# A change to a kernel

A Trainium2 kernel in raw Bass. Each change is traced through the code before it is run; then its result is given, and at the end why.

## The inputs

From the reference program:

~~~python
D_MODEL = 1024
BATCH = 1
SEQ = 512
DEPTH = 4
DEC_BATCH = 1
DEC_SEQ = 64
PAST_LEN = 256
CHUNK = 64
N_MIXERS = 3
N_SB = (DEPTH + 2) // 3
N_CONV = (DEPTH + 1) // 3
N_GLA = DEPTH // 3
SB_HEADS = 16
SB_HEAD_DIM = D_MODEL // SB_HEADS
SB_Q_BLOCK = 128
CONV_WIDTH = 3
GLA_HEADS = 4
GLA_KEY_DIM = D_MODEL // 2
GLA_VALUE_DIM = D_MODEL
GLA_DK = GLA_KEY_DIM // GLA_HEADS
GLA_DV = GLA_VALUE_DIM // GLA_HEADS
GLA_GATE_RANK = 16
GLA_GATE_NORMALIZER = 16.0
GLA_IN_DIM = 2 * GLA_KEY_DIM + 2 * GLA_VALUE_DIM + GLA_GATE_RANK
MLP_HIDDEN = 4 * D_MODEL
NORM_EPS = 1e-6
kernel_name = 'hybrid_stickbreak_shortconv_gla_stream_step'
_drawn_inputs = setup_inputs
def setup_inputs(seed: int = 0) -> dict:
    key = jax.random.key(seed)
    ks = jax.random.split(key, 24)
    f32 = jnp.float32
    def nrm(k, shape, scale=1.0):
        return jax.random.normal(k, shape, f32) * scale
    def w(k, shape, fan_in):
        return jax.random.normal(k, shape, f32) * (fan_in ** -0.5)
    def gain(k, shape):
        return 1.0 + 0.1 * jax.random.normal(k, shape, f32)
    return {
        'x_prompt': nrm(ks[0], (BATCH, SEQ, D_MODEL)),
        'x_sample': nrm(ks[1], (DEC_BATCH, DEC_SEQ, D_MODEL)),
        'cache_sb_k': nrm(ks[2], (N_SB, DEC_BATCH, PAST_LEN, SB_HEADS, SB_HEAD_DIM)),
        'cache_sb_v': nrm(ks[3], (N_SB, DEC_BATCH, PAST_LEN, SB_HEADS, SB_HEAD_DIM)),
        'state_conv': nrm(ks[4], (N_CONV, DEC_BATCH, CONV_WIDTH - 1, D_MODEL)),
        'state_gla': nrm(ks[5], (N_GLA, DEC_BATCH, GLA_HEADS, GLA_DK, GLA_DV), 0.5),
        'norm_mix': gain(ks[6], (DEPTH, D_MODEL)),
        'norm_mlp': gain(ks[7], (DEPTH, D_MODEL)),
        'sb_w_qkv': w(ks[8], (N_SB, D_MODEL, 3 * D_MODEL), D_MODEL),
        'sb_w_o': w(ks[9], (N_SB, D_MODEL, D_MODEL), D_MODEL),
        'conv_w_in': w(ks[10], (N_CONV, D_MODEL, 3 * D_MODEL), D_MODEL),
        'conv_w': w(ks[11], (N_CONV, CONV_WIDTH, D_MODEL), CONV_WIDTH),
        'conv_w_out': w(ks[12], (N_CONV, D_MODEL, D_MODEL), D_MODEL),
        'gla_w_in': w(ks[13], (N_GLA, D_MODEL, GLA_IN_DIM), D_MODEL),
        'gla_w_gk2': w(ks[14], (N_GLA, GLA_GATE_RANK, GLA_KEY_DIM), GLA_GATE_RANK),
        'gla_b_gk': nrm(ks[15], (N_GLA, GLA_KEY_DIM), 0.1),
        'gla_norm': gain(ks[16], (N_GLA, GLA_DV)),
        'gla_w_o': w(ks[17], (N_GLA, GLA_VALUE_DIM, D_MODEL), GLA_VALUE_DIM),
        'mlp_w_up': w(ks[18], (DEPTH, D_MODEL, MLP_HIDDEN), D_MODEL),
        'mlp_w_down': w(ks[19], (DEPTH, MLP_HIDDEN, D_MODEL), MLP_HIDDEN),
        'norm_final': gain(ks[20], (D_MODEL,)),
    }
def setup_inputs(seed=0):
    import zlib
    import numpy as np
    out = dict(_drawn_inputs(seed))
    spreads = {}
    factors = {}
    for name, (base, spread) in spreads.items():
        noise = np.random.default_rng([zlib.crc32(name.encode()), seed]).standard_normal(out[name].shape)
        drawn = base * np.exp(spread * noise) if base else spread * noise
        out[name] = __import__('jax').numpy.asarray(drawn.astype(out[name].dtype))
    for name, factor in factors.items():
        out[name] = (out[name] * factor).astype(out[name].dtype)
    return out
~~~

## The kernel

This version passes the check below. Parts that the changes do not touch are left out, as marked.

~~~python
from contextlib import ExitStack
import concourse.bass as bass
from concourse import mybir
F32 = mybir.dt.float32
F32R = mybir.dt.float32r
BF16 = mybir.dt.bfloat16
U8 = mybir.dt.uint8
ALU = mybir.AluOpType
ACT = mybir.ActivationFunctionType
P = 128
EPS = 1e-6
CLAMP = 2.0 ** 62
MASKED = -1e30
TRI = 8.0
D = 1024
KC = D // P
TP = 512
TS = 64
T = TP + TS
HALF = T // 2
NT = 5
SLAB = 256
HEADS = 16
HD = 64
PAST = 256
IN_SLABS = 3 * D // SLAB
OUT_SLABS = D // SLAB
GROUPS = 4
LAYER_SLABS = IN_SLABS + OUT_SLABS + GROUPS * 2 * OUT_SLABS
SLABS = 4 * LAYER_SLABS
# ... lines 31 to 38 stand in the diff
GH = 4
GDK, GDV = 128, 256
GT = GH * T
TB_X, TB_VEC = 0, 9
# ... lines 43 to 47 left out
def trunk(nc, x_prompt, x_sample, cache_sb_k, cache_sb_v, state_conv, state_gla, norm_mix, norm_mlp, sb_w_qkv, sb_w_o,
          conv_w_in, conv_w, conv_w_out, gla_w_in, gla_w_gk2, gla_b_gk, gla_norm, gla_w_o, mlp_w_up, mlp_w_down,
          norm_final, y_prompt, y_sample, sb_k_p, sb_v_p, sb_k_s, sb_v_s, conv_p, conv_s, gla_p, gla_s):
    with ExitStack() as ctx:
        def sb(name, shape, dt):
            return ctx.enter_context(nc.sbuf_tensor(name, shape, dt))
        def sem(name):
            return ctx.enter_context(nc.semaphore(name))
        def passing(name, shape, dt):
# ... lines 57 to 73 stand in the diff
        dec = sb("dec", [P, GH, NT], F32)
        rt, rt_m, rt_l = (sb(n, [P, NT], F32) for n in ("rt", "rt_m", "rt_l"))
        e2 = sb("e2", [P, 2 * 580], F32)
# ... lines 77 to 84 stand in the diff
        ahi = sb("ahi", [P, KC, T], F32R)
        alo = sb("alo", [P, KC, T], F32R)
        stg = passing("stg", [P, 9216], F32)
        rankw = passing("rankw", [P, 2, KC, P], F32R)
        hhi = sb("hhi", [P, KC, T], F32R)
        hlo = sb("hlo", [P, KC, T], F32R)
        duo = [ctx.enter_context(nc.psum_tensor(f"bank{i}", [P, D], F32)) for i in range(4)]
        bank = [duo[i // 2][:, 512 * (i % 2):512 * (i % 2) + 512] for i in range(8)]
        def flat(a, b):
            return big[:, a:b, :].rearrange("p c t -> p (c t)")
# ... lines 95 to 97 left out
        slab_in = [sem("slab_in0"), sem("slab_in1")]
        w_hi = sem("w_hi")
        w_lo = sem("w_lo")
        chunk_done = sem("chunk_done")
        acc_free = sem("acc_free")
        sq_ready, ssq_add, xg_hi, xg_ready = sem("sq_ready"), sem("ssq_add"), sem("xg_hi"), sem("xg_ready")
        norm_sum, norm_v, norm_a = sem("norm_sum"), sem("norm_v"), sem("norm_a")
        hid_sq, hid_hi, hid_ready = sem("hid_sq"), sem("hid_hi"), sem("hid_ready")
        mix_hi, mix_ready = sem("mix_hi"), sem("mix_ready")
        x_in = [sem(f"x_in{i}") for i in range(NT)]
        vec_in, const_ready, pool_step = sem("vec_in"), sem("const_ready"), sem("pool_step")
# ... lines 109 to 116 stand in the diff
        rank_hi, rank_lo, rank_mm, gkl_ready, gk_mm, reset_ready = (sem(n) for n in
                                                                    ("rank_hi", "rank_lo", "rank_mm", "gkl_ready",
                                                                     "gk_mm", "reset_ready"))
        gate_n, gate_e, gate_c, gate_l, gate_m, gate_sum = (sem(n) for n in ("gate_n", "gate_e", "gate_c", "gate_l",
                                                                             "gate_m", "gate_sum"))
        og_e, og_c, og_l, og_m, og_s, og_g = (sem(n) for n in ("og_e", "og_c", "og_l", "og_m", "og_s", "og_g"))
        vt_tp, vt_v, vt_a = sem("vt_tp"), sem("vt_v"), sem("vt_a")
        kd_diff, kq_exp, qi_ready, kd_ready = (sem(n) for n in ("kd_diff", "kq_exp", "qi_ready",
                                                                          "kd_ready"))
        gl_mm, gl_cp = sem("gl_mm"), sem("gl_cp")
        lv_l, lv_r, lv_e, lv_q, lv_k = sem("lv_l"), sem("lv_r"), sem("lv_e"), sem("lv_q"), sem("lv_k")
        o_mm, s_mm, s_new = sem("o_mm"), sem("s_mm"), sem("s_new")
        o_sq, o_ms, o_ln, o_rs, o_sc, ot_mm, o_gated, o_hi = (sem(n) for n in ("o_sq", "o_ms", "o_ln", "o_rs", "o_sc", "ot_mm",
                                                                              "o_gated", "o_hi"))
        stored = sem("stored")
        tails_ready, tails_tp, tails_out = sem("tails_ready"), sem("tails_tp"), sem("tails_out")
        kv_stored = sem("kv_stored")
        y_ev, y_tp, y_raw, y_v, y_a, y_stored = (sem(n) for n in ("y_ev", "y_tp", "y_raw", "y_v", "y_a", "y_stored"))
# ... lines 135 to 137 left out
        mix_out = [cols(sb_w_o[0]), cols(conv_w_out[0]), cols(gla_w_o[0]), cols(sb_w_o[1])]
        def slabs(eng, count, body, peeled=0):
            for s in range(peeled):
                body(s, s % 2)
            if peeled < count:
                with eng.Fori(0, (count - peeled) // 2) as i:
                    for u in range(2):
                        body(2 * i + (peeled + u), u)
        CK = stg[:, 7168:9216].rearrange("p (j f) -> p j f", j=2)
        VT = mixs[:, 0:5120].rearrange("p (t f) -> p t f", t=NT)
# ... lines 148 to 172 stand in the diff
        def heads(t):
            return t.rearrange("p (h t) -> p h t", h=GH)
        def states(t):
            return t.rearrange("p (h e) -> p h e", h=GH)
        SS, SP_ = states(mixs[:, 5120:6144]), [states(mixs[:, 6144 + D * i:7168 + D * i]) for i in range(2)]
        Cs = stg[:, 0:GT]
        att = stg[:, GT:GT + 2048].rearrange("p (h t) -> p h t", h=GH)
        ats = stg[0:TS, GT + 2048:2 * GT].rearrange("p (h t) -> p h t", h=GH)
        LV = [stg[:, (2 + i) * GT:(3 + i) * GT] for i in range(2)]
# ... lines 182 to 188 left out
        O = big[:, 8:16, :]
        OT = [mixs[:, 8192:9216], e2[:, 0:D]]
# ... lines 191 to 218 left out
        def _(sp):
            for t in range(NT):
                src = x_prompt[0, t * P:(t + 1) * P, :] if t < 4 else x_sample[0]
                n = P if t < 4 else TS
                sp.dma_start(flat(0, 9)[0:n, t * D:(t + 1) * D], src).then_inc(x_in[t], 16)
# ... lines 224 to 233 stand in the diff
                    for i, of in enumerate((0, 2 * D, D)):
                        load(base + OUT_SLABS * i, mix_in[layer][:, :, of:of + D], OUT_SLABS)
                elif layer == 1:
                    for s in range(IN_SLABS):
                        col = P * in_chunk(layer, s, 0)
                        sp.wait_ge(w_lo, base + s + 1)
# ... lines 240 to 246 stand in the diff
                    load(b + OUT_SLABS, cols(mlp_w_down[layer][g * D:(g + 1) * D, :]), OUT_SLABS)
            for t in range(NT):
                dst, n = (y_prompt[0, t * P:(t + 1) * P, :], P) if t < 4 else (y_sample[0], TS)
                sp.wait_ge(y_v, t + 2)
                sp.wait_ge(y_a, t + 1)
                sp.dma_start(dst, VT[0:n, t, :]).then_inc(y_stored, 16)
            sp.wait_ge(y_stored, 16 * NT)
            sp.wait_ge(kv_stored, 16 * 8)
            sp.wait_ge(stored, 16 * STORES)
        @block.tensor
        def _(pe):
            pe.sem_inc(chunk_done, 3)
            def project(base, a_hi, a_lo, ready, ready_base, count, norm=None, between=None):
                def body(s, u):
                    pe.wait_ge(w_lo, base + s + 3)
                    for m in range(2):
                        acc = bank[2 * m:2 * m + 2]
# ... lines 264 to 266 left out
                        for k in range(KC):
                            if m == 0:
                                pe.wait_ge(ready, ready_base + k + 1)
# ... lines 270 to 281 left out
            def sum_squares(i):
                pe.wait_ge(ssq_add, 9 * (i + 1))
                if i == 0:
                    pe.wait_ge(const_ready, CONSTS)
# ... lines 286 to 302 left out
            for c in range(KC):
                mm = pe.transpose(bank[0][:, c * TS:(c + 1) * TS], x0[0:TS, 4 * D + c * P:4 * D + (c + 1) * P],
                                  ident[0:TS, 0:TS])
            mm.then_inc(tp_ready, 1)
            pe.wait_ge(vec_in, 16 * VEC_DMAS)
            bank_free(TB_VEC)
            pe.transpose(bank[1][:, 0:V_ROWS], e2[0:V_ROWS, 0:P], ident[0:V_ROWS, 0:V_ROWS]).then_inc(tp_ready, 1)
            def stick_breaking(layer, sb_index):
# ... lines 311 to 393 stand in the diff
                        pe.wait_ge(sbt_a if n % 2 else sbt_v, tb // 2 + n // 2)
                    for i in range(4):
                        c, j = 2 * n + i // 2, i % 2
                        mm = pe.transpose(bk[:, i * P:(i + 1) * P], CK[:, j, c * P:(c + 1) * P], ident[:])
                    mm.then_inc(sbt_ready, 1)
                def values(n):
                    t, g = V_ORDER[n - 4]
                    bk, w = bank[6 + n % 2], P if t < 4 else TS
                    pe.wait_ge(sbt_a if n % 2 else sbt_v, tb // 2 + n // 2)
                    for c in range(4):
                        mm = pe.transpose(bk[0:w, c * P:(c + 1) * P], big[:, 16 + 4 * g + c, t * P:t * P + w], ident[:])
                    mm.then_inc(sbt_ready, 1)
                scores(0)
                pe.wait_ge(ck_in, 16 * (sb_index + 1))
# ... lines 408 to 427 stand in the diff
                    for n in KEYS_AT[2 * s + m]:
                        t, g = n // 2, n % 2
                        bk, w = bank[4 + n % 4], P if t < 4 else TS
                        if n >= 4:
                            pe.wait_ge(sbt_a if n % 2 else sbt_v, tb // 2 + BATCHES // 2 + (n - 4) // 2 + 1)
                        for i in range(4):
                            mm = pe.transpose(bk[0:w, i * P:(i + 1) * P], big[:, 8 + 4 * g + i, t * P:t * P + w], ident[:])
# ... lines 435 to 532 left out
                def turned(t):
                    w = P if t < 4 else TS
                    pe.wait_ge(o_sc, t + 1)
                    if t:
                        pe.wait_ge(o_gated, t)
                    for c in range(KC):
                        mm = pe.transpose(bank[6 + c // 4][:, c % 4 * w:(c % 4 + 1) * w], OT[t % 2][0:w, c * P:(c + 1) * P],
                                          ident[0:w, 0:w])
                    mm.then_inc(ot_mm, 1)
# ... lines 542 to 606 left out
        def _(act):
# ... lines 608 to 613 left out
            def run(base, count, epilogue, norm=None, last=False, between=None):
                whole = last or between is not None
                def body(s, u):
# ... lines 617 to 627 left out
                if peel(count, norm, whole) < count:
                    first = peel(count, norm, whole)
# ... lines 630 to 634 left out
            def at(t, j):
# ... lines 636 to 664 left out
            act.activation(whi[:, 0], raw[:, 0], ACT.Copy).then_inc(w_hi, 1)
# ... lines 666 to 670 left out
            def sb_evacuate(sb_index, n, dst, src):
                act.wait_ge(sbt_ready, (BATCHES + KBATCHES) * sb_index + n + 1)
                act.activation(dst, src, ACT.Copy).then_inc(sbt_a, 1)
            def values(sb_index, n):
                t, g = V_ORDER[n - 4]
                w = P if t < 4 else TS
                sb_evacuate(sb_index, n, VT[0:w, t, g * 512:(g + 1) * 512], bank[7][0:w, :])
            def keys_out(sb_index):
                def between(s, m):
                    for n in KEYS_AT[2 * s + m]:
                        if n % 2:
                            t, g = n // 2, n % 2
                            w = P if t < 4 else TS
                            dst = KT[:, t, g * 512:(g + 1) * 512] if t < 4 else e2[0:TS, g * 512:(g + 1) * 512]
                            sb_evacuate(sb_index, BATCHES + n, dst, bank[4 + n % 4][0:w, :])
# ... lines 686 to 737 stand in the diff
                    act.wait_ge(g_ready, c + 1)
                    act.activation(hhi[:, c, :], big[:, c, :], ACT.Copy).then_inc(mix_hi, 1)
            def decays(li):
# ... lines 741 to 745 left out
                act.activation(d, d, ACT.Exp, scale=1 / 16).then_inc(lv_e, 1)
            def linear_hooks(s, m):
                def gate_exp(r):
                    act.wait_ge(gate_n, r + 1)
                    act.activation(dt3[:, 2 * r:2 * r + 2, :], Cs3[:, 2 * r:2 * r + 2, :], ACT.Exp).then_inc(gate_e, 1)
                def gate_ln(r):
                    act.wait_ge(gate_c, r + 1)
                    d = dt3[:, 2 * r:2 * r + 2, :]
                    act.activation(d, d, ACT.Ln, bias=1.0).then_inc(gate_l, 1)
# ... lines 755 to 762 left out
                if s == 10 and m == 0:
                    act.wait_ge(gl_mm, group(7, 0))
                    act.activation(LV[0], Cs, ACT.Exp, scale=-1 / 16).then_inc(kq_exp, 1)
# ... lines 766 to 785 left out
            def linear_attention(layer):
                for n in range(1, 15, 2):
                    act.wait_ge(vt_tp, n + 1)
                    src = bank[(4 + n) % 8]
# ... lines 790 to 796 left out
                def squares(t):
                    w = P if t < 4 else TS
                    act.wait_ge(o_mm, t + 1)
                    for h in range(GH):
                        ins = act.activation(unused[0:w, h * GDV:(h + 1) * GDV],
# ... lines 802 to 889 left out
        def _(dve):
# ... lines 891 to 895 left out
            def run(base, count, epilogue, norm=None, last=False, between=None, unrolled=False):
                def body(s, u):
# ... lines 898 to 907 left out
            def at(t, j):
                return t[:, j, :] if isinstance(j, int) else t[:, bass.ds(j, 1), :]
            def part(t, j, cols_):
# ... lines 911 to 924 left out
            def inverse_root(i):
                dve.wait_ge(norm_sum, i + 1)
                for h in range(2):
                    ins = dve.tensor_scalar(ms[:, h * HALF:(h + 1) * HALF], bank[6 + h][:, 0:HALF], -1 / (TRI * D), EPS,
# ... lines 929 to 942 left out
            def project_out(layer):
                def epilogue(s, u, m):
                    if layer == 1 and isinstance(s, int) and (s, m) == (0, 0):
                        dve.wait_ge(kv_stored, 16 * 4)
                    for h in range(2):
                        hs = slice(h * HALF, (h + 1) * HALF)
                        dst, acc = part(big, in_chunk(layer, s, m), hs), bank[2 * m + h][:, 0:HALF]
                        if layer in (0, 3) and 2 * s + m < 8:
                            ins = dve.scalar_tensor_tensor(dst, acc, HD ** -0.5, rstd[:, hs], ALU.mult, ALU.mult)
                        elif layer == 2 and 2 * s + m < GH:
                            ins = dve.scalar_tensor_tensor(dst, acc, float(GDK) ** -0.5, rstd[:, hs], ALU.mult, ALU.mult)
                        else:
                            ins = dve.tensor_tensor(dst, acc, rstd[:, hs], ALU.mult)
                    ins.then_inc(acc_free, 1)
                return epilogue
            def sb_evacuate(sb_index, n, dst, src):
                dve.wait_ge(sbt_ready, (BATCHES + KBATCHES) * sb_index + n + 1)
                dve.tensor_copy(dst, src).then_inc(sbt_v, 1)
            def values(sb_index, n):
                t, g = V_ORDER[n - 4]
                w = P if t < 4 else TS
                sb_evacuate(sb_index, n, VT[0:w, t, g * 512:(g + 1) * 512], bank[6][0:w, :])
            def keys_out(sb_index):
                def between(s, m):
                    for n in KEYS_AT[2 * s + m]:
                        if n % 2 == 0:
                            t, g = n // 2, n % 2
                            w = P if t < 4 else TS
                            dst = KT[:, t, g * 512:(g + 1) * 512] if t < 4 else e2[0:TS, g * 512:(g + 1) * 512]
                            sb_evacuate(sb_index, BATCHES + n, dst, bank[4 + n % 4][0:w, :])
# ... lines 973 to 990 stand in the diff
                    dve.tensor_tensor(hlo[:, p, TP:T], osbank[:, 0:TS], hhi[:, p, TP:T].bitcast(F32),
# ... lines 992 to 1010 stand in the diff
                u, y = U[c % 2], big[:, 16 + c, :]
                dve.wait_ge(u_ready, c + 1)
                dve.tensor_scalar(conv_y[:], u[:, 0:578], w[0], None, ALU.mult).then_inc(y_ready, 1)
# ... lines 1014 to 1019 left out
            def convolution(s, m):
# ... lines 1021 to 1025 left out
                elif s % 3 == 2:
                    dve.wait_ge(acc_free, 2 * (first_slab(1) + s) + m + 5)
                    dve.wait_ge(y_ready, 3 * c + 3)
                    dve.tensor_tensor(big[:, c, :], big[:, c, :], big[:, 16 + c, :], ALU.mult).then_inc(g_ready, 1)
# ... lines 1030 to 1035 left out
            def lo_part(layer, c, src):
                dve.wait_ge(mix_hi, 8 * layer + c + 1)
                dve.tensor_tensor(hlo[:, c, :], src, hhi[:, c, :].bitcast(F32), ALU.subtract).then_inc(mix_ready, 1)
            def right_exponents(li):
# ... lines 1040 to 1042 left out
                if half == 64:
                    for h in range(GH):
                        (cl, cr), (_, dr) = prompt_halves(Cs, h), prompt_halves(d, h)
                        ins = dve.tensor_tensor(dr, cl[:, :, 63:64].to_broadcast([P, 4, 64]), cr, ALU.subtract)
                else:
                    (cl, cr), (_, dr) = halves(Cs, half), halves(d, half)
                    mid = cl[:, :, half - 1:half].to_broadcast([P, GT // (2 * half), half])
                    ins = dve.tensor_tensor(dr, mid, cr, ALU.subtract)
                ins.then_inc(lv_r, 1)
            def decayed_queries(li):
                half, d = LEVELS[li], LV[li % 2]
                dve.wait_ge(lv_e, li)
                if half == 64:
                    for h in range(GH):
                        dr, qr = prompt_halves(d, h)[1], prompt_halves(Q, h)[1]
                        ins = dve.tensor_tensor(dr, qr, dr, ALU.mult)
                else:
                    dr, qr = halves(d, half)[1], halves(Q, half)[1]
                    ins = dve.tensor_tensor(dr, qr, dr, ALU.mult)
                ins.then_inc(lv_q, 1)
            def merge_group(li, h):
                half, n = LEVELS[li], group(li, h)
                rows, w = (P, P) if h < GH else (TS, TS)
# ... lines 1066 to 1071 left out
                else:
                    a = a.rearrange("p (t b s) -> p t b s", t=4, s=2 * half)[:, :, :, half:2 * half]
                    src = b[0:rows, 0:2 * w].rearrange("p (t b s) -> p t b s", t=4, s=half)
# ... lines 1075 to 1227 left out
            for layer in range(4):
# ... lines 1229 to 1235 left out
                def residual(b, i, gain):
                    def epilogue(s, u, m):
# ... lines 1238 to 1240 left out
                        for h in range(2):
                            hs = slice(h * HALF, (h + 1) * HALF)
                            ins = dve.tensor_tensor(part(X, j, hs), bank[2 * m + h][:, 0:HALF], part(X, j, hs),
# ... lines 1244 to 1252 left out
                def hidden(b, g):
                    def epilogue(s, u, m):
                        c = 2 * s + m
                        n = 8 * (GROUPS * layer + g)
                        for h in range(2):
                            hs = slice(h * HALF, (h + 1) * HALF)
                            ins = dve.scalar_tensor_tensor(relu_t[m][:, hs], bank[2 * m + h][:, 0:HALF], 0.0, rstd[:, hs],
# ... lines 1260 to 1290 left out
        def _(pool):
            steps = [0]
            def made(ins):
                ins.then_inc(pool_step, 1)
                steps[0] += 1
                pool.wait_ge(pool_step, steps[0])
            made(pool.memset(ident[:], 0.0))
            pool.affine_select(ident[:], ident[:], [[-1, P]], ALU.not_equal, 1.0, base=0,
                               channel_multiplier=1).then_inc(ident_ready, 1)
            row = 0
            for src, n in ((norm_mix.rearrange("l (c p) -> (l c) p", p=P), 32),
                           (norm_mlp.rearrange("l (c p) -> (l c) p", p=P), 32),
                           (norm_final.rearrange("(c p) -> c p", p=P), 8),
                           (conv_w[0].rearrange("i (c p) -> (i c) p", p=P), 24),
                           (gla_b_gk[0].rearrange("(c p) -> c p", p=P), 4),
                           (gla_norm[0].rearrange("(c p) -> c p", p=P), 2),
                           (state_conv[0, 0].rearrange("i (c p) -> (i c) p", p=P), 16)):
# ... lines 1308 to 1324 stand in the diff
            def add_squares(i):
                pool.memset(ssq, 0.0).then_inc(ssq_add, 1)
                with pool.Fori(0, KC if i < 8 else KC - 1) as j:
# ... lines 1328 to 1339 left out
            pool.dma_start(rank_raw[:], gla_w_in[0].rearrange("(k p) c -> p k c", p=P)[:, :, 3 * D:3 * D + 16])                .then_inc(rank_in, 16)
# ... lines 1341 to 1391 left out
            def linear_attention(layer):
                base = first_slab(layer)
                def left_exponents(li):
# ... lines 1395 to 1397 left out
                    if half == 64:
                        for h in range(GH):
                            (cl, _), (dl, _) = prompt_halves(Cs, h), prompt_halves(d, h)
                            ins = pool.tensor_tensor(dl, cl, cl[:, :, 63:64].to_broadcast([P, 4, 64]), ALU.subtract)
# ... lines 1402 to 1482 left out
    for i, shape in enumerate(OUTPUTS):
# ... lines 1484 to 1487 left out
~~~

## The check

Each version is built for the chip and then run in the instruction-level simulator with its race detector on. The run must end, and the outputs must be finite and agree with the reference within bounds. A version can fail by a data race, a semaphore race, a deadlock, NaN or inf, wrong values, a read of memory that it has not written, or a refusal by the build. The simulator fills memory that was never written with NaN and refuses most reads of bytes that still belong to an earlier tile.

## Change 1, to the kernel above

~~~diff
--- before.py
+++ after.py
@@ -31,8 +31,14 @@
 V_MIX, V_MLP, V_FIN, V_CONV, V_BG, V_GN, V_STATE, V_ROWS = 0, 32, 64, 72, 96, 100, 102, 118
 PAIRS = HEADS // 2
 UNITS = 3 * PAIRS
-WIDE = [448, 512, 512]
-LN_MAX = 44.0
+SEGMENTS = [[(0, 0, 384), (384, 385, 128), (512, 514, 384), (896, 899, 128)],
+            [(0, 0, 256), (256, 257, 320), (576, 578, 256)],
+            [(0, 0, 512), (512, 513, 512)]]
+RUNS = [[(0, 0, 384, 2, 512, 514), (384, 385, 128, 2, 512, 514)],
+        [(0, 0, 256, 2, 576, 578), (256, 257, 320, 1, 0, 0)],
+        [(0, 0, 512, 2, 512, 513)]]
+WIDE = [1024, 832, 1024]
+TURNED = [1024, 896, 1024]
 BATCHES = 14
 KBATCHES = 10
 KEYS_AT = [[0], [1], [2], [3], [4, 5], [6, 7], [8], [9]]
@@ -57,17 +63,15 @@
             with nc.sbuf_tensor(name, shape, dt) as t:
                 return t
         X = sb("X", [P, KC, T], F32)
-        split_q = passing("split_q", [P, 8 * T], F32R)
         big = sb("big", [P, 3 * KC, T], F32)
         rstd = sb("rstd", [P, T], F32)
         vec = sb("vec", [P, V_ROWS], F32)
         ident = sb("ident", [P, P], F32)
         identb = sb("identb", [P, P], BF16)
         negones = sb("negones", [P, P], F32)
-        tri = sb("tri", [P, P], F32)
-        sums = sb("sums", [P, 2, P], F32R)
-        maskb = sb("maskb", [P, 192], BF16)
-        mask01 = sb("mask01", [P, 192], F32)
+        identh = sb("identh", [P // 2, P], BF16)
+        maskb = sb("maskb", [P, P], BF16)
+        mask01 = sb("mask01", [P, P], F32)
         lmask = sb("lmask", [P, 8, P // 2], U8)
         x_sq = sb("x_sq", [P, NT], F32)
         rank_raw = sb("rank_raw", [P, KC, 16], F32)
@@ -77,8 +81,8 @@
         conv_y = sb("conv_y", [P, 578], F32)
         tails = sb("tails", [P, 2, 2, KC], F32)
         tails_t = sb("tails_t", [4 * KC, P], F32)
-        split_r = passing("split_r", [P, 4 * D], F32R)
         raw = sb("raw", [P, 2, KC, SLAB], F32)
+        w_f = passing("w_f", [P, 8 * D], F32)
         whi = sb("whi", [P, 2, KC, SLAB], F32R)
         wlo = sb("wlo", [P, 2, KC, SLAB], F32R)
         mixs = passing("mixs", [P, 9216], F32)
@@ -109,8 +113,9 @@
         ident_ready, x_squared = sem("ident_ready"), sem("x_squared")
         tp_ready, ev_v, ev_a = sem("tp_ready"), sem("ev_v"), sem("ev_a")
         ck_in, cv_in = sem("ck_in"), sem("cv_in")
-        z_ready, e_ready, l_ready, sp_ready = (sem(n) for n in ("z_ready", "e_ready", "l_ready", "sp_ready"))
-        sp_hi, sp_lo, r_ready, a_ready, av_done = (sem(n) for n in ("sp_hi", "sp_lo", "r_ready", "a_ready", "av_done"))
+        z_ready, keep_ready, beta_ready = (sem(n) for n in ("z_ready", "keep_ready", "beta_ready"))
+        ones_ready, kept, a_ready = sem("ones_ready"), sem("kept"), sem("a_ready")
+        turned_a, at_ready, av_done = sem("turned_a"), sem("at_ready"), sem("av_done")
         sbt_ready, sbt_v, sbt_a = sem("sbt_ready"), sem("sbt_v"), sem("sbt_a")
         u_ready, y_ready, g_ready, conv_pre = sem("u_ready"), sem("y_ready"), sem("g_ready"), sem("conv_pre")
         rank_in, wgk_in, gs_in = sem("rank_in"), sem("wgk_in"), sem("gs_in")
@@ -148,25 +153,20 @@
         CV = mixs[:, 5120:7168].rearrange("p (j f) -> p j f", j=2)
         CKT = mixs[:, 7168:9216].rearrange("p (c k) -> p c k", c=KC)
         KT = flat(0, 8)[:, 0:4 * D].rearrange("p (t f) -> p t f", t=4)
-        scr = flat(16, 24)
-        def weighted(u):
-            e = stg[:, (u + 1) * D:(u + 2) * D] if u < 3 else e2[:, 0:D] if u % 5 == 4 else scr[:, u % 5 * D:(u % 5 + 1) * D]
-            return e.rearrange("p (e c) -> p e c", e=2)
-        def parts(u):
-            if u == UNITS - 1:
-                both = split_q[:, 4 * T:8 * T]
-            elif u % 4 == 3:
-                both = split_r[:, 2 * D:4 * D]
-            elif u % 4 == 2:
-                both = hlo[:, :, :].rearrange("p c t -> p (c t)")[:, 2560:4608] if u < 12 else split_q[:, 0:4 * T]
-            else:
-                hi, lo = (w[:, 1].rearrange("p k c -> p (k c)")[:, u % 4 * D:(u % 4 + 1) * D] for w in (whi, wlo))
-                return [v.rearrange("p (e c) -> p e c", e=2) for v in (hi, lo)]
-            return [both[:, i * D:(i + 1) * D].rearrange("p (e c) -> p e c", e=2) for i in range(2)]
-        zduo = [duo[i][:, :].rearrange("p (e c) -> p e c", e=2) for i in range(3)]
-        obank, osbank = bank[6], bank[7]
-        def last_sum(u):
-            return u - u % 3 + 2
+        raw_f = raw[:, :, :, :].rearrange("p u k c -> p (u k c)")
+        whi_f, wlo_f = w_f[:, 2 * D:4 * D], w_f[:, 6 * D:8 * D]
+        keep = [whi_f[:, 0:1028], raw_f[:, 3072:3907], e2[:, 0:1026]]
+        beta = [wlo_f[:, 0:D], whi_f[:, 1028:1860], wlo_f[:, D:2 * D]]
+        AT = [raw_f[:, 0:3 * D], flat(16, 24)[:, 0:3 * D]]
+        AT_PLACE = [D, 0, 2 * D]
+        zs = [duo[0], duo[1]]
+        turned_bank, obank, osbank = duo[2], bank[6], bank[7]
+        def runs(t, at, size, n, step):
+            v = t[:, at:at + size]
+            return v if n == 1 else bass.AP(v.tensor, v.offset, [v.ap[0], [step, n], [1, size]])
+        def backward(t, at, size):
+            v = t[:, at:at + size]
+            return bass.AP(v.tensor, v.offset + size - 1, [v.ap[0], [-1, size]])
         V_ORDER = [(t, g) for g in range(2) for t in (2, 3, 4, 1, 0)]
         U = [e2[:, 580 * i:580 * i + 580] for i in range(2)]
         prompt, sample = slice(0, TP), slice(TP, T)
@@ -224,10 +224,10 @@
             def load(base, w, count, units=None):
                 def body(s, u):
                     sp.wait_ge(w_lo, base + s + 1)
-                    if units is not None and isinstance(s, int) and s == 1:
-                        sp.wait_ge(r_ready, units - 3)
+                    if units is not None and s in (1, 2):
+                        sp.wait_ge(av_done, units)
                     sp.dma_start(raw[:, u], w[:, :, bass.ds(s * SLAB, SLAB)]).then_inc(slab_in[u], 16)
-                slabs(sp, count, body, 0 if units is None else 2)
+                slabs(sp, count, body, 0 if units is None else count)
             for layer in range(4):
                 base = first_slab(layer)
                 if layer == 2:
@@ -240,7 +240,7 @@
                         sp.dma_start(raw[:, s % 2], mix_in[layer][:, :, col:col + SLAB]).then_inc(slab_in[s % 2], 16)
                 else:
                     load(base, mix_in[layer], IN_SLABS)
-                load(base + IN_SLABS, mix_out[layer], OUT_SLABS, UNITS * (layer // 3 + 1) if layer in (0, 3) else None)
+                load(base + IN_SLABS, mix_out[layer], OUT_SLABS, PAIRS * (layer // 3) + PAIRS - 1 if layer in (0, 3) else None)
                 for g in range(GROUPS):
                     b = base + IN_SLABS + OUT_SLABS + 2 * OUT_SLABS * g
                     load(b, cols(mlp_w_up[layer][:, g * D:(g + 1) * D]), OUT_SLABS)
@@ -311,83 +311,91 @@
                 first, tb = UNITS * sb_index, (BATCHES + KBATCHES) * sb_index
                 pe.wait_ge(acc_free, 2 * (first_slab(layer) + IN_SLABS) + 4)
                 def scores(u):
-                    p, b, z = u // 3, 2 - u % 3, zduo[u % 3]
-                    if u >= 3:
-                        pe.wait_ge(a_ready, first + u - 2)
-                    if u == 1:
-                        pe.wait_ge(sbt_v, tb // 2 + 1)
-                    def masked(e, lo, hi, start):
-                        pe.matmul(z[:, e, lo:hi], identb[:], maskb[:, 0:hi - lo], start=start, stop=False,
-                                  skip_group_check=True)
-                    def scored(lo, hi, keys, q_lo):
+                    p, z = u // 3, zs[u % 2]
+                    if u >= 2:
+                        pe.wait_ge(beta_ready, first + u - 1)
+                    def masked(at, start):
+                        pe.matmul(z[:, at:at + P], identb[:], maskb[:], start=start, stop=False, skip_group_check=True)
+                    def scored(i, places):
+                        for e in range(2):
+                            r = slice(HD * e, HD * e + HD)
+                            n = P * (i + 1)
+                            mm = pe.matmul(z[:, places[e]:places[e] + n], big[r, p, P * i:P * i + P], big[r, 8 + p, 0:n],
+                                           start=False, stop=False, skip_group_check=True)
+                        return mm
+                    def sampled(at, keys):
                         for e in range(2):
                             r = slice(HD * e, HD * e + HD)
                             k = keys(r)
-                            mm = pe.matmul(z[0:k.shape[1], e, lo:hi], k, big[r, p, q_lo:q_lo + hi - lo], start=False,
-                                           stop=False, skip_group_check=True)
+                            mm = pe.matmul(z[r, at:at + k.shape[1]], big[r, p, TP:T], k, start=False, stop=False,
+                                           skip_group_check=True)
                         return mm
-                    for e in range(2):
-                        masked(e, 0, P, True)
-                        if b == 2:
-                            masked(e, 256, 448, False)
-                    if b == 2:
-                        scored(0, 256, lambda r: big[r, 8 + p, 256:384], 256)
-                        scored(256, 384, lambda r: big[r, 8 + p, 384:512], 384)
-                        scored(384, 448, lambda r: big[r, 8 + p, 512:576], 512).then_inc(z_ready, 1)
-                    elif b == 1:
-                        scored(0, 384, lambda r: big[r, 8 + p, 128:256], 128)
-                        scored(384, 448, lambda r: CKT[r, p, 0:128], 512)
-                        scored(448, 512, lambda r: CKT[r, p, 128:256], 512).then_inc(z_ready, 1)
+                    if u % 3 == 0:
+                        for e in range(2):
+                            masked(512 * e + 256, True)
+                            masked(512 * e + 384, False)
+                        scored(2, (0, 512))
+                        scored(0, (384, 896)).then_inc(z_ready, 1)
+                    elif u % 3 == 1:
+                        masked(128, True)
+                        pe.matmul(z[:, 512:576], identh[:], maskb[0:HD, 0:HD], start=True, stop=False, skip_group_check=True)
+                        masked(704, False)
+                        scored(1, (0, 576))
+                        if u == 1:
+                            pe.wait_ge(sbt_v, tb // 2 + 1)
+                        sampled(256, lambda r: CKT[r, p, :])
+                        sampled(512, lambda r: big[r, 8 + p, TP:T]).then_inc(z_ready, 1)
                     else:
-                        scored(0, 512, lambda r: big[r, 8 + p, 0:128], 0).then_inc(z_ready, 1)
-                def cumulative(u):
-                    b, z = 2 - u % 3, zduo[u % 3]
-                    for part, ready in ((0, sp_hi), (1, sp_lo)):
-                        pe.wait_ge(ready, first + u + 1)
                         for e in range(2):
-                            def acc(which, lo, hi, back, of):
-                                return pe.matmul(z[:, e, lo:hi], sums[:, which, :], parts(u - back)[part][:, e, of:of + hi - lo],
-                                                 start=False, stop=False, skip_group_check=True)
-                            mm = acc(0, 0, WIDE[u % 3], 0, 0)
-                            if b == 2:
-                                mm = acc(1, 128, 256, 0, 256)
-                            elif b == 1:
-                                acc(1, 128, 384, 1, 0)
-                                acc(1, 256, 384, 1, 256)
-                                acc(1, 384, 448, 1, 384)
-                                acc(1, 448, 512, 1, 384)
-                                mm = acc(1, 384, 448, 0, 448)
-                            elif b == 0:
-                                acc(1, 128, 512, 1, 0)
-                                acc(1, 256, 512, 2, 0)
-                                mm = acc(1, 384, 512, 2, 256)
-                    mm.then_inc(r_ready, 1)
-                def weighted_values(u):
-                    p, b, a = u // 3, 2 - u % 3, weighted(u)
+                            masked(512 * e + 384, True)
+                        scored(3, (0, 512)).then_inc(z_ready, 1)
+                def turned(u):
+                    a = beta[u % 3]
                     pe.wait_ge(a_ready, first + u + 1)
-                    if u == 0:
-                        pe.wait_ge(sbt_v, tb // 2 + BATCHES // 2)
-                        pe.wait_ge(sbt_a, tb // 2 + BATCHES // 2)
-                    elif b == 2:
-                        pe.wait_ge(mix_ready, 8 * layer + p)
-                    if u == 1:
-                        pe.wait_ge(cv_in, 16 * (sb_index + 1))
-                    def valued(o, lo, hi, v, rows, of, start, stop):
+                    if u:
+                        pe.wait_ge(at_ready, first + u)
+                    def turn(at, src, rows=P):
+                        return pe.transpose(turned_bank[0:rows, at:at + P], a[:, src:src + rows], ident[:])
+                    if u % 3 == 1:
+                        for b in range(2):
+                            for e in range(2):
+                                turn(256 * b + P * e, 576 * e + P * b)
+                        turn(512, 256)
+                        turn(640, 384)
+                        mm = turn(768, 512, TS)
+                    else:
+                        for b in range(4):
+                            for e in range(2):
+                                mm = turn(256 * b + P * e, 512 * e + P * b)
+                    mm.then_inc(turned_a, 1)
+                def values_of(p, part):
+                    at = AT[p % 2]
+                    def valued(o, lo, hi, v, rows, a, start, stop):
                         for e in range(2):
                             hc = slice((2 * p + e) * HD, (2 * p + e + 1) * HD)
-                            mm = pe.matmul(o[HD * e:HD * e + HD, lo:hi], v(hc), a[0:rows, e, of:of + hi - lo], start=start,
-                                           stop=stop, skip_group_check=True)
+                            mm = pe.matmul(o[HD * e:HD * e + HD, lo:hi], v(hc), a(e), start=start, stop=stop,
+                                           skip_group_check=True)
                         return mm
-                    if b == 2:
-                        valued(obank, 256, 512, lambda hc: VT[:, 2, hc], P, 0, True, False)
-                        valued(obank, 384, 512, lambda hc: VT[:, 3, hc], P, 256, False, False)
-                        valued(osbank, 0, TS, lambda hc: VT[0:TS, 4, hc], TS, 384, True, False).then_inc(av_done, 1)
-                    elif b == 1:
-                        valued(obank, 128, 512, lambda hc: VT[:, 1, hc], P, 0, False, False)
-                        valued(osbank, 0, TS, lambda hc: CV[:, 0, hc], P, 384, False, False)
-                        valued(osbank, 0, TS, lambda hc: CV[:, 1, hc], P, 448, False, True).then_inc(av_done, 1)
+                    if part == 0:
+                        pe.wait_ge(at_ready, first + 3 * p + 3)
+                        if p == 0:
+                            pe.wait_ge(sbt_v, tb // 2 + BATCHES // 2)
+                            pe.wait_ge(sbt_a, tb // 2 + BATCHES // 2)
+                            pe.wait_ge(cv_in, 16 * (sb_index + 1))
+                        else:
+                            pe.wait_ge(mix_ready, 8 * layer + p)
+                        valued(obank, 128, 512, lambda hc: VT[:, 0, hc], P, lambda e: runs(at, P * e, P, 3, D), True, False)
+                        valued(obank, 0, 128, lambda hc: VT[:, 0, hc], P, lambda e: at[:, 1792 + P * e:1920 + P * e], False, False)
+                    elif part == 1:
+                        valued(obank, 128, 512, lambda hc: VT[:, 1, hc], P, lambda e: runs(at, 256 + P * e, P, 3, D), False, False)
+                        valued(obank, 256, 512, lambda hc: VT[:, 2, hc], P, lambda e: runs(at, 1536 + P * e, P, 2, D), False, False)
                     else:
-                        valued(obank, 0, 512, lambda hc: VT[:, 0, hc], P, 0, False, True).then_inc(av_done, 1)
+                        valued(obank, 384, 512, lambda hc: VT[:, 3, hc], P, lambda e: at[:, 2816 + P * e:2944 + P * e], False, True)
+                        for j in range(2):
+                            valued(osbank, 0, TS, lambda hc: CV[:, j, hc], P,
+                                   lambda e: at[:, 512 + P * j + HD * e:512 + P * j + HD * e + HD], j == 0, False)
+                        valued(osbank, 0, TS, lambda hc: VT[0:TS, 4, hc], TS,
+                               lambda e: at[0:TS, 768 + HD * e:768 + HD * e + HD], False, True).then_inc(av_done, 1)
                 def cached_keys(n):
                     bk = bank[6 + n % 2]
                     if n >= 2:
@@ -408,20 +416,21 @@
                 cached_keys(0)
                 cached_keys(1)
                 scores(1)
-                scores(2)
                 cached_keys(2)
                 cached_keys(3)
-                for n in range(4, 8):
-                    values(n)
-                cumulative(0)
-                for n in range(8, BATCHES):
-                    values(n)
-                for k in range(1, UNITS):
-                    if k + 2 < UNITS:
-                        scores(k + 2)
-                    cumulative(k)
-                    weighted_values(k - 1)
-                weighted_values(UNITS - 1)
+                values(4)
+                values(5)
+                scores(2)
+                for k in range(UNITS + 4):
+                    if 1 <= k <= UNITS:
+                        turned(k - 1)
+                    if k + 3 < UNITS:
+                        scores(k + 3)
+                    if k < 4:
+                        values(2 * k + 6)
+                        values(2 * k + 7)
+                    else:
+                        values_of((k - 4) // 3, (k - 4) % 3)
             def keys_out(sb_index):
                 tb = (BATCHES + KBATCHES) * sb_index
                 def between(s, m):
@@ -686,52 +695,54 @@
                 return between
             def stick_breaking(layer, sb_index):
                 first = UNITS * sb_index
-                def exponents(u):
-                    if u == 0 and sb_index:
+                def keeping(u):
+                    if u == 0:
                         act.wait_ge(kv_stored, 16 * 4 * sb_index)
-                    if u >= 5:
-                        act.wait_ge(av_done, first + u - 4)
+                    if u >= 3:
+                        act.wait_ge(a_ready, first + u - 2)
                     act.wait_ge(z_ready, first + u + 1)
-                    w = WIDE[u % 3]
-                    act.activation(weighted(u)[:, :, 0:w], zduo[u % 3][:, :, 0:w], ACT.Exp).then_inc(e_ready, 1)
-                def logs(u):
-                    e = weighted(u)[:, :, 0:WIDE[u % 3]]
-                    act.wait_ge(e_ready, first + u + 1)
-                    act.activation(e, e, ACT.Ln, bias=1.0).then_inc(l_ready, 1)
+                    for at, to, size, n, step, to_step in RUNS[u % 3]:
+                        ins = act.activation(runs(keep[u % 3], to, size, n, to_step), runs(zs[u % 2], at, size, n, step),
+                                             ACT.Sigmoid, scale=-1.0)
+                    ins.then_inc(keep_ready, 1)
+                def breaking(u):
+                    if u >= 3:
+                        act.wait_ge(turned_a, first + u - 2)
+                    act.activation(beta[u % 3], zs[u % 2][:, 0:WIDE[u % 3]], ACT.Sigmoid).then_inc(beta_ready, 1)
                 def weights(u):
-                    w = WIDE[u % 3]
-                    act.wait_ge(r_ready, first + u + 1)
-                    act.activation(weighted(u)[:, :, 0:w], zduo[u % 3][:, :, 0:w], ACT.Exp).then_inc(a_ready, 1)
+                    p, w, place = u // 3, TURNED[u % 3], AT_PLACE[u % 3]
+                    act.wait_ge(turned_a, first + u + 1)
+                    if p >= 2:
+                        act.wait_ge(av_done, PAIRS * sb_index + p - 1)
+                    act.activation(AT[p % 2][:, place:place + w], turned_bank[:, 0:w], ACT.Copy).then_inc(at_ready, 1)
                 def output(p):
-                    act.wait_ge(av_done, first + 3 * p + 3)
+                    act.wait_ge(av_done, PAIRS * sb_index + p + 1)
                     act.activation(hhi[:, p, 0:TP], obank[:, :], ACT.Copy)
                     act.activation(hhi[:, p, TP:T], osbank[:, 0:TS], ACT.Copy).then_inc(mix_hi, 1)
                 def cached_keys(n):
                     sb_evacuate(sb_index, n, CKT[:, 2 * n:2 * n + 2, :].rearrange("p c k -> p (c k)"), bank[7][:, :])
-                exponents(0)
+                act.preload_act_table_set("sigmoid_and_others")
+                keeping(0)
+                breaking(0)
                 cached_keys(1)
-                logs(0)
-                exponents(1)
+                keeping(1)
+                breaking(1)
                 cached_keys(3)
-                logs(1)
                 values(sb_index, 5)
-                exponents(2)
-                values(sb_index, 7)
-                weights(0)
-                values(sb_index, 9)
-                logs(2)
-                values(sb_index, 11)
-                values(sb_index, 13)
-                exponents(3)
-                for k in range(2, UNITS + 1):
-                    weights(k - 1)
-                    if k % 3 == 1:
-                        output((k - 4) // 3)
-                    if k + 1 < UNITS:
-                        logs(k + 1)
+                for k in range(UNITS + 1):
+                    if k >= 7 and k % 3 == 1:
+                        output((k - 7) // 3)
                     if k + 2 < UNITS:
-                        exponents(k + 2)
+                        keeping(k + 2)
+                    if k:
+                        weights(k - 1)
+                    if k + 2 < UNITS:
+                        breaking(k + 2)
+                    if k < 4:
+                        values(sb_index, 2 * k + 7)
+                output(PAIRS - 2)
                 output(PAIRS - 1)
+                act.preload_act_table_set("natural_log_exp_and_others")
             def convolution(s, m):
                 if s % 3 == 2:
                     c = 2 * (s // 3) + m
@@ -973,18 +984,19 @@
                 return between
             def stick_breaking(layer, sb_index):
                 first = UNITS * sb_index
-                def softplus(u):
-                    w = WIDE[u % 3]
-                    s = weighted(u)[:, :, 0:w]
-                    hi, lo = (t[:, :, 0:w] for t in parts(u))
-                    dve.wait_ge(l_ready, first + u + 1)
-                    dve.scalar_tensor_tensor(s, s, LN_MAX, zduo[u % 3][:, :, 0:w], ALU.min, ALU.max).then_inc(sp_ready, 1)
-                    dve.wait_ge(sp_ready, first + u + 1)
-                    if u >= 4:
-                        dve.wait_ge(r_ready, first + last_sum(u - 4) + 1)
-                    dve.tensor_copy(hi, s).then_inc(sp_hi, 1)
-                    dve.wait_ge(sp_hi, first + u + 1)
-                    dve.tensor_tensor(lo, s, hi.bitcast(F32), ALU.subtract).then_inc(sp_lo, 1)
+                def tails(u):
+                    dve.wait_ge(keep_ready, first + u + 1)
+                    for _, at, size in SEGMENTS[u % 3]:
+                        v = backward(keep[u % 3], at, size)
+                        ins = dve.tensor_tensor_scan(v, v, v, 1.0, ALU.mult, ALU.bypass)
+                    ins.then_inc(kept, 1)
+                def weights(u):
+                    dve.wait_ge(kept, first + u + 1)
+                    dve.wait_ge(beta_ready, first + u + 1)
+                    for at, of, size, n, step, of_step in RUNS[u % 3]:
+                        b = runs(beta[u % 3], at, size, n, step)
+                        ins = dve.tensor_tensor(b, b, runs(keep[u % 3], of + 1, size, n, of_step), ALU.mult)
+                    ins.then_inc(a_ready, 1)
                 def output(p):
                     dve.wait_ge(mix_hi, 8 * layer + p + 1)
                     dve.tensor_tensor(hlo[:, p, 0:TP], obank[:, :], hhi[:, p, 0:TP].bitcast(F32), ALU.subtract)
@@ -992,19 +1004,24 @@
                                       ALU.subtract).then_inc(mix_ready, 1)
                 def cached_keys(n):
                     sb_evacuate(sb_index, n, CKT[:, 2 * n:2 * n + 2, :].rearrange("p c k -> p (c k)"), bank[6][:, :])
+                if sb_index:
+                    dve.wait_ge(kv_stored, 16 * 4 * sb_index)
+                for kind in range(3):
+                    for _, at, size in SEGMENTS[kind]:
+                        ins = dve.memset(keep[kind][:, at + size:at + size + 1], 1.0)
+                ins.then_inc(ones_ready, 1)
                 cached_keys(0)
-                softplus(0)
+                dve.wait_ge(ones_ready, sb_index + 1)
                 cached_keys(2)
                 values(sb_index, 4)
-                softplus(1)
-                values(sb_index, 6)
-                values(sb_index, 8)
-                values(sb_index, 10)
-                values(sb_index, 12)
-                for u in range(2, UNITS):
-                    softplus(u)
-                    if u % 3 == 1 and u > 1:
-                        output(u // 3 - 1)
+                for u in range(UNITS):
+                    tails(u)
+                    if u >= 7 and u % 3 == 1:
+                        output((u - 7) // 3)
+                    weights(u)
+                    if u < 4:
+                        values(sb_index, 2 * u + 6)
+                output(PAIRS - 2)
                 output(PAIRS - 1)
             def taps(c):
                 w = [vec[:, V_CONV + 8 * i + c:V_CONV + 8 * i + c + 1] for i in range(3)]
@@ -1308,17 +1325,12 @@
                 pool.dma_start(e2[row:row + n, 0:P], src).then_inc(vec_in, 16)
                 row += n
             pool.memset(negones[:], -TRI).then_inc(const_ready, 1)
-            made(pool.memset(tri[:], -1.0))
-            made(pool.affine_select(tri[:], tri[:], [[-1, P]], ALU.is_ge, 0.0, base=0, channel_multiplier=1))
-            pool.tensor_copy(sums[:, 0, :], tri[:]).then_inc(const_ready, 1)
-            pool.wait_ge(const_ready, 1)
-            pool.tensor_scalar(sums[:, 1, :], negones[:], 1 / TRI, None, ALU.mult).then_inc(const_ready, 1)
             made(pool.memset(mask01[:], 1.0))
-            for lo, hi in ((0, P), (P, 192)):
-                made(pool.affine_select(mask01[:, lo:hi], mask01[:, lo:hi], [[1, hi - lo]], ALU.is_gt, 0.0, base=0,
-                                        channel_multiplier=-1))
+            made(pool.affine_select(mask01[:], mask01[:], [[-1, P]], ALU.is_gt, 0.0, base=0, channel_multiplier=1))
             pool.tensor_scalar(maskb[:], mask01[:], 1.0, -MASKED, ALU.subtract, ALU.mult).then_inc(const_ready, 1)
             pool.wait_ge(ident_ready, 1)
+            for e in range(2):
+                pool.tensor_copy(identh[:, HD * e:HD * e + HD], ident[0:HD, 0:HD]).then_inc(const_ready, 1)
             pool.tensor_copy(identb[:], ident[:]).then_inc(const_ready, 1)
             def at(t, j):
                 return t[:, j, :] if isinstance(j, int) else t[:, bass.ds(j, 1), :]
~~~

### Trace

1. Hunks in order.
 - Constants: SEGMENTS, RUNS, WIDE and TURNED replace WIDE and LN_MAX.
 - Buffers: `split_q`, `split_r`, `tri`, `sums` go; `identh` arrives, `maskb` and `mask01` shrink, `w_f` is a passing tensor after `raw`.
 - Semaphores: `keep_ready`, `beta_ready`, `ones_ready`, `kept`, `turned_a`, `at_ready` arrive; `av_done` now counts pairs.
 - Views: `keep`, `beta`, `AT`, `zs` (banks 0-3), `turned_bank` (banks 4-5), `runs`, `backward`.
 - SP: the slab waits for `mix_out`.
 - PE: scores with queries on partitions, transposes, values.
 - ACT: two Sigmoids and the copy to AT.
 - DVE: a reversed scan and a product.
 - Pool: mask constants.

2. Space. A `passing` tensor is freed at return, so the next allocations cover it. `w_f` is 8*1024*4 = 32768 bytes; `whi` plus `wlo` is 2*16384 = 32768, an exact fit. `whi_f` = w_f[2D:4D] is whi[:,1], and `wlo_f` is wlo[:,1]. The resident set shrinks: `tri` and `sums` go, and `identh` adds 256 bytes. Closed.

3. Extents. keep[0] ends at 899+128+1 = 1028; keep[1] at 578+256+1 = 835, and 3072+835 = 3907; keep[2] at 513+512+1 = 1026 of e2's 1160. beta[1] is 1860-1028 = 832 = WIDE[1]. AT holds 3072 in 1024-wide places. All fit.

4. Constants. The old `const_ready` increments are negones, sums twice, maskb, identb: 5. The new ones are negones, maskb, two identh, identb: 5. CONSTS is unseen, but the total is unchanged. The mask keeps p - j > 0, hence strictly earlier keys with queries on partitions. `identh` (K=64, M=128) puts the 64x64 mask on both halves. Closed.

5. Scores. Unit 0: `masked(512 * e + 256, True)` clears each bank; the mask at 384 and the scores at 0..255 meet clear bits and overwrite, while diagonal blocks accumulate. That is how the Trainium skill's PSUM page describes a write without the clearing flag. Unit 1: bank 0 is started by the mask at 128, bank 1 by the one at 512. Blocks at 0, 576 (ends 832), 256..511 and 512..575 stay inside their banks. `sampled` writes partitions 64e from rows 64e. Could two row tiles meet in one bank? Within each `sampled` call they use different quadrants. Around bank 1, `scored` for e=1 and the e=0 `sampled(512)` are separated by two other matmuls, and the skill gives in-order starts and ends for MATMULs. A conflict is not shown.

6. Scan. Over each segment backward with initial 1.0, keep[k] becomes the product from k to the end. The weight uses `of + 1`; the last element reads the memset one. Ones sit at 384, 513, 898, 1027 / 256, 577, 834 / 512, 1025. RUNS writes 0:384 and 514:898, then 385:513 and 899:1027, skipping them all. kind 1 writes 0:256, 578:834, 257:577; also skipped. Masked entries give keep 1 and beta 0. `dve.wait_ge(ones_ready, sb_index + 1)` and the `kept` wait order the reads. Values are right.

7. Do the memsets hit whi[:,1] while PE still uses input slab 11? DVE's own epilogue for that slab consumes PE's finished chunks first; the accumulator order needs it. ACT's first write waits `z_ready`, which PE raises after `acc_free` for all input slabs. For layer 3, DVE and ACT both wait `kv_stored` 64 before touching e2. Closed.

8. Turning. Unit 0 puts b=0..3 at 256b+128e, landing at D; block 0 is at 1024+768 = 1792. Unit 1 at place 0: prompt 0..511, cache 512 and 640, sample 768. Unit 2 at 2048. Values read 128e with three steps of D (queries 128:512), 1792, 256+128e by three, 1536 by two, 2816: these match. ACT copies 896 columns on all partitions for unit 1, while 768..895 has only 64 new rows. Is the rest unwritten? Unit 0 wrote all 1024 columns on 128 partitions, so it is stale but finite, and only `at[0:TS, 768...]` is used. Closed.

9. Semaphores, first trips. scores(0); cached keys 0, 1; scores(1) waits DVE's key copy; keys 2, 3; values 4, 5; scores(2) needs `beta_ready` 1, which ACT supplied. k=0: scores(3) needs 2, supplied by breaking(1). ACT k=1: keeping(3) needs `a_ready` 1, then weights(0) needs `turned_a` 1, given by PE k=1 from DVE u=0. DVE takes values 4, 6, ..., 12 and ACT 5, ..., 13: seven evacuations each, the count `values_of(0,0)` awaits.

10. Middle trip. PE k=6 gives `av_done` 1. ACT k=7 does output(0); DVE u=7 does it after tails(7), whose `keep_ready` 8 came from ACT k=5. PE k=7 values_of(1,0) waits `mix_ready` 1; DVE does not need PE's later work for that. Then turned(7) at k=8. No cycle.
 Last: ACT k=22 and DVE u=22 do output(5), then 6 and 7 after the loops. PE k=25 waits `mix_ready` for pair 6, k=27 is (7,2). Closed.

11. AT reuse. weights for p>=2 waits `av_done` p-1, so pair p-2 is consumed. AT[1] lies over V in big 16..23; weights(3) waits `turned_a` 4, and PE's turned(3) at k=4 follows values 12 and 13 at k=3. V is no longer needed there.

12. Slabs. Slab 1 goes to raw[:,1], over keep[1] and part of AT[0]; slab 2 to raw[:,0]. Both wait `av_done` 7 (15 later). Pair 6 is the last in AT[0]. keep[1]'s last user is unit 22: values_of(6,2) is at k=24, after turned(22) at k=23, which waited `a_ready` 23. Closed. Slab 0 is loaded early and must be split before weights(0) overwrites raw[:,0]; the split inside `run` is left out. The initial `whi[:, 0]` copy ahead of the loops and PE's `base + s + 3` fit a split one slab ahead, so it precedes attention on ACT and DVE.

13. Banks afterwards. values_of part 0 waits `at_ready` 24, so z and turned banks are drained before the output projection and `keys_out`. obank is refilled only after `mix_ready`, which follows both readers.

14. Operands. PE reads SBUF, ACT reads PSUM and the scan reads SBUF in one quadrant. The moving operand is [128, 3, 128] against a two-dimensional 384-wide output: element counts agree, but the builder's shape rule is not shown. The negative step stays in bounds, and no printed rule refuses bypass in a scan.

15. The riskiest access is the slab DMA into raw[:,1] over keep[1], closed by `sp.wait_ge(av_done, units)` with turned(22) ahead of it. No fault is met; what remains is the unseen split in `run` and builder acceptance of the strided operands. The forecast is a pass.

Verdict before the run: it passes the check (chance of passing: 75 in 100).

### Result

The version failed with a data race.

~~~text
PsumBankConflict: PSUM bank conflict (core 0): PE WRITE(bank1) and the earlier PE WRITE(bank1) both use PSUM bank 3, partitions 0-31, and nothing orders them: the earlier instruction is PE instruction #1213 and engine PE is only synchronized with PE instructions through #1195. PSUM collision: two Tensor Engine matmuls from different row tiles (stationary operands at SBUF partitions 0 and 64, tiling mode 64x128) write the same PSUM bank quadrant (partitions 0-127 and 0-127) without ordering. The PE array runs different row tiles of one tiling mode concurrently; on trn2 this is NRT error 1004 (PSUM_COLLISION) at 4 or more fp32 columns per matmul and silently wrong sums at 1-2 columns.
Prior Instruction I-1836 :  PE Matmult out=[dt.float32@bank1_set+512:[[1024, 128], [1, 64]]] in=[dt.bfloat16@maskb_set:[[128, 64], [1, 64]], dt.bfloat16@identh_set:[[128, 64], [1, 128]]] start_tensor_calc=True stop_tensor_calc=False tile_size=(64, 128) tile_position=(0, 0) 
Current Instruction I-1839 :  PE Matmult out=[dt.float32@bank1_set+576:[[1024, 128], [1, 256]]] in=[dt.float32@big_set+889344:[[13824, 64], [1, 256]], dt.float32@big_set+884864:[[13824, 64], [1, 128]]] start_tensor_calc=False stop_tensor_calc=False tile_size=(64, 128) tile_position=(64, 0) 
~~~

## Trying a fix

The message names I-1836, the mask product `identh[:]` by `maskb[0:HD, 0:HD]` at column 512 of `zs[1]`, and I-1839, the e=1 product of `scored(1, (0, 576))`. Column 512 begins bank 3; 576 to 831 lies there too. The mask contracts partitions 0-63, the score 64-127: different row tiles of mode 64x128, both writing partitions 0-127. The matmuls between supply no wait. The new half-height `identh` set it off; step 5 missed this pair. The mask needs all 128 rows: `ident[:, 0:HD]` copied twice has zero lower rows, so it yields the same finite values in the same bytes. Step 5's argument from queue order also leaves `sampled` meeting `scored` from the opposite row tile: e=1 in bank 2, e=0 in bank 3. Those differ in tiling mode, so the message does not condemn them, but one completion wait on PE orders both.

~~~diff
--- before.py
+++ after.py
@@ -70,5 +70,5 @@
         identb = sb("identb", [P, P], BF16)
         negones = sb("negones", [P, P], F32)
-        identh = sb("identh", [P // 2, P], BF16)
+        identh = sb("identh", [P, P], BF16)
         maskb = sb("maskb", [P, P], BF16)
         mask01 = sb("mask01", [P, P], F32)
@@ -117,4 +117,5 @@
         ones_ready, kept, a_ready = sem("ones_ready"), sem("kept"), sem("a_ready")
         turned_a, at_ready, av_done = sem("turned_a"), sem("at_ready"), sem("av_done")
+        rows_done = sem("rows_done")
         sbt_ready, sbt_v, sbt_a = sem("sbt_ready"), sem("sbt_v"), sem("sbt_a")
         u_ready, y_ready, g_ready, conv_pre = sem("u_ready"), sem("y_ready"), sem("g_ready"), sem("conv_pre")
@@ -339,7 +340,8 @@
                     elif u % 3 == 1:
                         masked(128, True)
-                        pe.matmul(z[:, 512:576], identh[:], maskb[0:HD, 0:HD], start=True, stop=False, skip_group_check=True)
+                        pe.matmul(z[:, 512:576], identh[:], maskb[:, 0:HD], start=True, stop=False, skip_group_check=True)
                         masked(704, False)
-                        scored(1, (0, 576))
+                        scored(1, (0, 576)).then_inc(rows_done, 1)
+                        pe.wait_ge(rows_done, PAIRS * sb_index + p + 1)
                         if u == 1:
                             pe.wait_ge(sbt_v, tb // 2 + 1)
@@ -1331,5 +1333,5 @@
             pool.wait_ge(ident_ready, 1)
             for e in range(2):
-                pool.tensor_copy(identh[:, HD * e:HD * e + HD], ident[0:HD, 0:HD]).then_inc(const_ready, 1)
+                pool.tensor_copy(identh[:, HD * e:HD * e + HD], ident[:, 0:HD]).then_inc(const_ready, 1)
             pool.tensor_copy(identb[:], ident[:]).then_inc(const_ready, 1)
             def at(t, j):
~~~

The mask now uses all 128 rows, as `masked` does, so no other row tile of its mode shares bank 3. The lower half adds zero times zero, and `identh` keeps its 256 bytes and two `const_ready` increments. The new semaphore rises once per pair, 16 in all, just before each wait, so it cannot deadlock. The risk is a later fault that this one hid: the left-out split over `raw`. Chance of passing: 66 in 100.

The patched version passed the check.

The pass confirms that the patched program orders or avoids the reported pair; it was not run on a chip. The 128-row mask cures the fault. `rows_done` likely adds more order than needed, since the message speaks of one mode. The wait on `rows_done` comes after both matmuls of the reported pair, so it cannot be what removed that conflict. "The mask needs all 128 rows" is too strong: a completion wait between mask and score would also order them.

## Why change 1 failed

The deciding rule is in the message and on the Trainium skill's PSUM page: two row tiles of one tiling mode may not write one bank and quadrant unless something orders them. The page gives error 1004 for such an overlap on a chip. Before the change, every mask in `scores` contracted 128 rows through `identb`, and `z[:, e, ...]` kept the scores of the two row tiles in separate banks.

The trace in hindsight. Step 5 went wrong. It asked "Could two row tiles meet in one bank?" but tested only `scored` e=1 against `sampled(512)` and the halves of each `sampled` call. The `identh` write was never listed as a row tile, although step 4 had recorded it as "K=64" and step 5 itself placed it and the block at 576 in one bank. Writing down contracted rows, start partition, mode and bank for each matmul of the `u % 3 == 1` branch would have shown the clash.

The closing reason did not carry its conclusion either. In-order starts and ends are not exclusion: the TensorE page shows row tiles starting about 4 ns apart and running together, and "separated by two other matmuls" is no ordering. The pair that step 5 did examine differs in mode, 64x128 against 64x64, so the message, which speaks of one mode, does not condemn it; the patched version orders that pair with `rows_done` all the same.

Step 5's "bank 0" and "bank 1" for unit 1 can be read only as the halves of `zs[1]`; in PSUM these are banks 2 and 3, and the message names bank 3. Step 15's "No fault is met" rests on step 5 and falls with it.

To carry over. When a change adds a matmul that contracts fewer than 128 rows, or moves the output of one to another bank, list its start partition, tiling mode, bank and quadrants beside every nearby partial-row matmul. Two row tiles of one mode in one bank and quadrant need an ordering that issue order and in-order completion do not give.
